# A change to a kernel

A Trainium2 kernel in Tile. Each change is traced through the code before it is run; then its result is given, and at the end why.

## The inputs

From the reference program:

~~~python
D_MODEL = 1024
BATCH = 1
SEQ = 1024
DEPTH = 2
GRID_W = 64
CTX_LEN = 256
N_MIXERS = 2
EPS = 1e-6
D_RNN = 1024
RG_BLOCKS = 8
RG_BLOCK = D_RNN // RG_BLOCKS
CONV_W = 4
CONV_LEFT = 2
RG_C = 8.0
DA_HEADS = 8
DA_HEAD_DIM = D_MODEL // DA_HEADS // 2
ROPE_THETA = 10000.0
Q_BLOCK = 128
N_EXPERTS = 32
N_GROUPS = 4
EXPERTS_PER_GROUP = N_EXPERTS // N_GROUPS
TOP_K = 2
D_EXPERT = 512
MOE_BLOCK = 128
kernel_name = 'hybrid_rglru_diffattn_groupmoe_block'
_drawn_inputs = setup_inputs
def setup_inputs(seed: int = 0) -> dict:
    key = jax.random.key(seed)
    ks = iter(jax.random.split(key, 40))
    f32 = jnp.float32
    nrm = lambda shape, sc: jax.random.normal(next(ks), shape, f32) * sc
    n_rg = (DEPTH + N_MIXERS - 1) // N_MIXERS
    n_da = DEPTH // N_MIXERS
    D = D_MODEL
    a8 = jax.random.uniform(next(ks), (n_rg, 2, D_RNN), f32, 0.9, 0.999)
    p = a8 ** (1.0 / RG_C)
    rg_lambda = jnp.log(p) - jnp.log1p(-p)
    return {
        'x': nrm((BATCH, SEQ, D), 1.0),
        'c': nrm((BATCH, D), 1.0),
        'ctx': nrm((BATCH, CTX_LEN, D), 1.0),
        'c_ctx': nrm((D,), 1.0),
        'w_mod': nrm((DEPTH, D, 6 * D), 0.5 * D ** -0.5),
        'b_mod': nrm((DEPTH, 6 * D), 0.02),
        'norm1_g': 1.0 + nrm((DEPTH, D), 0.05),
        'norm2_g': 1.0 + nrm((DEPTH, D), 0.05),
        'rg_w_in': nrm((n_rg, D, 2 * D_RNN), D ** -0.5),
        'rg_conv_w': nrm((n_rg, CONV_W, D_RNN), CONV_W ** -0.5),
        'rg_conv_b': nrm((n_rg, D_RNN), 0.02),
        'rg_gate_a_w': nrm((n_rg, 2, RG_BLOCKS, RG_BLOCK, RG_BLOCK), RG_BLOCK ** -0.5),
        'rg_gate_a_b': nrm((n_rg, 2, D_RNN), 0.02),
        'rg_gate_x_w': nrm((n_rg, 2, RG_BLOCKS, RG_BLOCK, RG_BLOCK), RG_BLOCK ** -0.5),
        'rg_gate_x_b': nrm((n_rg, 2, D_RNN), 0.02),
        'rg_lambda': rg_lambda,
        'rg_w_out': nrm((n_rg, D_RNN, D), D_RNN ** -0.5),
        'da_w_qkv': nrm((n_da, D, 3 * D), D ** -0.5),
        'da_lambda': nrm((n_da, 4, DA_HEAD_DIM), 0.1),
        'da_subln_g': 1.0 + nrm((n_da, 2 * DA_HEAD_DIM), 0.05),
        'da_w_o': nrm((n_da, D, D), D ** -0.5),
        'router_w': nrm((D, N_EXPERTS), D ** -0.5),
        'router_bias': nrm((N_EXPERTS,), 0.01),
        'moe_w_gate': nrm((DEPTH, N_EXPERTS, D, D_EXPERT), D ** -0.5),
        'moe_w_up': nrm((DEPTH, N_EXPERTS, D, D_EXPERT), D ** -0.5),
        'moe_w_down': nrm((DEPTH, N_EXPERTS, D_EXPERT, D), D_EXPERT ** -0.5),
        'final_g': 1.0 + nrm((D,), 0.05),
    }
def setup_inputs(seed=0):
    import zlib
    import numpy as np
    out = dict(_drawn_inputs(seed))
    spreads = {}
    factors = {'rg_gate_a_b': 6.961, 'rg_gate_x_b': 4.724, 'da_subln_g': 4.146}
    for name, (base, spread) in spreads.items():
        noise = np.random.default_rng([zlib.crc32(name.encode()), seed]).standard_normal(out[name].shape)
        drawn = base * np.exp(spread * noise) if base else spread * noise
        out[name] = __import__('jax').numpy.asarray(drawn.astype(out[name].dtype))
    for name, factor in factors.items():
        out[name] = (out[name] * factor).astype(out[name].dtype)
    return out
~~~

## The kernel

This version passes the check below. Parts that the changes do not touch are left out, as marked.

~~~python
import math
from contextlib import ExitStack
import numpy as np
import concourse.bass as bass
import concourse.tile as tile
from concourse import mybir
from concourse._compat import with_exitstack
from concourse.masks import make_identity
F32 = mybir.dt.float32
F32R = mybir.dt.float32r
I32 = mybir.dt.int32
AF = mybir.ActivationFunctionType
OP = mybir.AluOpType
AX = mybir.AxisListType
PSUM = bass.MemoryType.PSUM
DRAM = bass.MemoryType.DRAM
P = 128
D = 1024
KD = D // P
S = 1024
C = 256
T = S + C
E = 32
F = 512
KF = F // P
NB = 8
UL = 2 + C + 2 + S + 1
# ... lines 28 to 30 left out
BIG = 1.0e30
# ... lines 32 to 37 left out
NT = 3
NR = 6
HALF = P // 2
Q = P // 4
def hi_lo(nc, hi, lo, src):
    nc.scalar.copy(hi, src)
    nc.vector.tensor_tensor(lo, src, hi.bitcast(F32), OP.subtract)
def mm3(nc, ps, lh, ll, rh, rl, start, stop):
    nc.tensor.matmul(ps, lh, rh, start=start, stop=False)
    nc.tensor.matmul(ps, ll, rh, start=False, stop=False)
    nc.tensor.matmul(ps, lh, rl, start=False, stop=stop)
@with_exitstack
def model(ctx, tc, A, out, dbg=None, stop=None):
# ... lines 51 to 53 left out
    def pool(name, bufs=1, side=None, space=None):
        kw = {}
        if space is not None:
            kw["space"] = space
        if side is not None:
            kw["side"] = side
        return tc.alloc_tile_pool(name=name, bufs=bufs, reuse_waits="tile" if space is not DRAM else "pool", **kw)
    dram = pool("dram", space=DRAM)
    modd = [dram.tile([2, 6 * D], F32, name=f"modd{l}") for l in range(2)]
    hsyd = dram.tile([D - P, T], F32, name="hsyd")
    xd = dram.tile([T, D], F32, name="xd")
    xe = dram.tile([S, D], F32, name="xe")
    od = dram.tile([S, D], F32, name="od")
    h2d = [dram.tile([T, D], F32, name="h2d0"), dram.tile([S, D], F32, name="h2d1")]
    yd = [dram.tile([2 * T, D], F32, name="yd0"), dram.tile([2 * S, D], F32, name="yd1")]
    slotd = [dram.tile([E * T, 3], I32, name="slotd0"), dram.tile([E * S, 3], I32, name="slotd1")]
# ... lines 70 to 76 stand in the diff
    modp = pool("modp")
    vec = modp.tile([P, 104], F32, name="vec")
    crg = modp.tile([P, 16], F32, name="crg")
# ... lines 80 to 87 left out
    nc.sync.dma_start(crow[0:8, :], A["c"].rearrange("o (j p) -> (o j) p", p=P))
    nc.sync.dma_start(crow[8:16, :], A["c_ctx"].rearrange("(j p) -> j p", p=P))
    vrow = pb.tile([104, P], F32, name="vrow")
    for r0, src in ((72, A["rg_lambda"][0].rearrange("d (b p) -> (d b) p", p=P)),
                    (0, A["rg_conv_w"][0].rearrange("k (b p) -> (k b) p", p=P)),
                    (32, A["rg_conv_b"].rearrange("o (b p) -> (o b) p", p=P)),
                    (40, A["rg_gate_a_b"][0].rearrange("d (b p) -> (d b) p", p=P)),
                    (56, A["rg_gate_x_b"][0].rearrange("d (b p) -> (d b) p", p=P)),
# ... lines 96 to 195 left out
    for _ in range(4):
# ... lines 197 to 206 left out
    nc.scalar.activation(t0, t0, AF.Exp, scale=-1.0)
# ... lines 208 to 220 left out
    for _ in mod0:
# ... lines 222 to 236 left out
    raws = {}
    def w_raw(key, src):
        raw = rawp.tile([P, KD, P], F32, name="raw", bufs=2)
        nc.sync.dma_start(raw, src)
        raws[key] = raw
    ws = {}
    def w_split(key):
        raw = raws.pop(key)
        wh = wsp.tile([P, KD, P], F32R, name="wh", bufs=2)
        wl = wsp.tile([P, KD, P], F32R, name="wl", bufs=2)
# ... lines 247 to 282 left out
    def b_trans(t):
        pt = psA.tile([P, KD, P], F32, name="pt", tag="pt", bufs=2)
        transpose_tile(pt, xn.pop(t))
        ht_ps[t] = pt
    def b_evac(t):
        pt = ht_ps.pop(t)
        v = 1 if t < 2 else 0
        h = pb.tile([P, KD, P], F32, name="hT", bufs=3)
        if t % 3 == 2:
            for j in range(KD):
                nc.scalar.activation(h[:, j, :], pt[:, j, :], AF.Identity, bias=mcol[0][:, v, j:j + 1],
                                     scale=mcol[0][:, v, 8 + j:9 + j])
        else:
            wide = lambda a: mcol[0][:, v, a:a + KD].unsqueeze(2).to_broadcast([P, KD, P])
# ... lines 297 to 303 left out
    def proj_piece(ps, w, piece):
        c0, n = piece
        wh, wl = w
# ... lines 307 to 354 left out
    upad = pcp.tile([P, UL], F32, name="upad")
# ... lines 356 to 410 left out
    def recur_a(b, gts):
        uc = uts.pop(b)[0]
        ts = []
        for d in range(2):
# ... lines 415 to 418 left out
            col = slice(d * 8 + b, d * 8 + b + 1)
# ... lines 420 to 425 left out
    def recur_b(gts, ts):
        for d in range(2):
            nc.scalar.activation(ts[d], ts[d], AF.Sqrt)
# ... lines 429 to 444 left out
        nc.vector.tensor_tensor(gts[2], gts[2], gts[3], OP.add)
        return gts[2]
# ... lines 447 to 453 stand in the diff
        return evac
    def y_block(b):
        if b not in ys:
            proj(("y", b), "y", y_evac(b))
        y = ys.pop(b)
        hs = hss.pop(b)
        nc.vector.tensor_tensor(y[:, 0:C], y[:, 0:C], hs[:, 0:C], OP.mult)
        nc.vector.tensor_tensor(y[:, C:T], y[:, C:T], hs[:, XO:UO], OP.mult)
        if b + 1 < NB:
# ... lines 463 to 470 left out
    for b in range(NB - 1):
# ... lines 472 to 524 left out
    htp.release()
    if stop == "c":
        for p_ in (wsp, rawp, modp, const, dram):
            p_.release()
        return
    wsp.release()
    rawp.release()
    modp.release()
    con2 = pool("con2")
    ones = con2.tile([P, P], F32, name="ones")
    nc.gpsimd.memset(ones, 1.0)
    upper = con2.tile([P, P], F32, name="upper")
    nc.gpsimd.affine_select(upper, ones, pattern=[[1, P]], compare_op=OP.is_gt, fill=0.0, base=0,
                            channel_multiplier=-1)
    spacer = con2.tile([1, 1], F32, name="spacer")
    ie = con2.tile([P, E], F32, name="ie")
    nc.gpsimd.iota(ie.bitcast(I32), pattern=[[1, E]], base=0, channel_multiplier=0)
    nc.vector.tensor_scalar(ie, ie.bitcast(I32), 1.0 / 64.0, None, op0=OP.mult)
    rwt = con2.tile([P, KD, E], F32, name="rwt")
# ... lines 544 to 558 stand in the diff
        st = {}
        def weights_pool():
            st["mraw"] = pool("mraw")
            st["raws"] = [st["mraw"].tile([P, 2048], F32, name=f"wr{i}") for i in range(NR)]
        if head is None:
# ... lines 564 to 572 stand in the diff
        def bank(kind, bufs):
            if "ps" in st:
                return st["ps"].tile([P, 512], F32, name=kind, bufs=bufs)
            return head.ps.tile([P, 512], F32, name=kind, tag="m", bufs=3)
        def raw_tile():
            return pd.tile([P, D], F32, name="straw", bufs=3)
        xt, o, h2s, h2t, sts, scat = {}, {}, {}, {}, {}, []
        lgt = pd.tile([P, n, E], F32, name="lgt")
        def load(i):
            if i < n:
                sts[i] = prep(0, raw_tile(), bank, i)
                xt[i] = pd.tile([P, D], F32, name="xres", bufs=3)
                nc.sync.dma_start(xt[i], x_src(i))
        def split(i):
            if i < n:
                src = prep(3, sts[i], bank, i)
                sh = pd.tile([P, KD, P], F32R, name="sth", bufs=2)
                sl = pd.tile([P, KD, P], F32R, name="stl", bufs=2)
                for s_ in src:
                    k = slice(s_[0], s_[0] + s_[1].shape[1])
                    hi_lo(nc, sh[:, k, :], sl[:, k, :], s_[1])
                sts[i] = (sh, sl)
        def matmuls(i, h):
            if i >= n:
                return
            sh, sl = sts[i]
# ... lines 599 to 606 stand in the diff
            raw = pd.tile([P, D], F32, name=name, bufs=bufs)
            nc.sync.dma_start(raw, w_src[j * P:(j + 1) * P, :])
# ... lines 609 to 620 stand in the diff
        def rows_load():
            gt = raw_tile()
            nc.sync.dma_start(gt, A["norm2_g"][l].partition_broadcast(P))
            for v in sorted({variant(t) for t in range(n)}):
                g1 = pd.tile([P, D], F32, name=f"gate{v}", bufs=1)
                bcast_mod(g1, l, v, 2)
                g2, s2, _ = mod_rows(pd, l, v, 3, 4, "norm2_g", f"m{v}", gt)
                rows[v] = (g1, g2, s2)
            nc.vector.memset(macc, 0.0)
            nc.gpsimd.iota(row[:, :, :, 0], pattern=[[0, 2], [P, n]], base=0, channel_multiplier=1)
            nc.gpsimd.iota(row[:, :, :, 1], pattern=[[N, 2], [P, n]], base=0, channel_multiplier=1)
# ... lines 632 to 635 left out
            p = o.pop((i, h))
            nc.vector.tensor_tensor(p, p, rows[variant(i)][0][:, c], OP.mult)
            nc.vector.tensor_tensor(xt[i][:, c], p, xt[i][:, c], OP.add)
# ... lines 639 to 653 stand in the diff
            h2t[i] = pd.tile([P, D], F32, name="h2t", bufs=1).rearrange("p (j t) -> p j t", j=KD)
            for g in range(2):
                pt = bank("pt2", 2).rearrange("p (a b) -> p a b", a=4)
                for j in range(4):
                    k = 4 * g + j
                    nc.tensor.transpose(pt[:, j, :], h2[:, k * P:(k + 1) * P], ident)
                nc.scalar.copy(h2t[i][:, 4 * g:4 * g + 4, :], pt)
        def logits(i):
            dst = bank("lg", 1)[:, 0:E]
            t = h2t.pop(i)
            for j in range(KD):
                nc.tensor.matmul(dst, t[:, j, :], rwt[:, j, :], start=(j == 0), stop=(j == KD - 1))
            nc.scalar.copy(lgt[:, i, :], dst)
        picks = {}
        def router(a, m):
            mx = max(g[1] for g in groups)
            B3, B4 = [P, m, E], [P, 2, m, E]
# ... lines 671 to 720 left out
        def slots(a, m):
            oh, t4, ei, mt = picks.pop(a)
            B4 = [P, 2, m, E]
            rk = bank("rk", 1)
# ... lines 725 to 748 left out
        def pick(i):
            while due:
                slots(*due.pop())
            if i in ends:
                due.append(ends[i])
                router(*ends[i])
        if head is None:
# ... lines 756 to 765 left out
            split(1)
# ... lines 767 to 769 left out
            for i in range(n):
# ... lines 771 to 773 left out
                for c in range(3 * i, min(3 * i + 3, NR)):
                    w_chunk(l, st["raws"][c], c // 6, c % 6)
                matmuls(i + 1, 0)
                resid(i + 1, 0)
                if i > 0:
                    logits(i - 1)
                split(i + 2)
                matmuls(i + 1, 1)
# ... lines 782 to 788 stand in the diff
            load(0)
            head.second(0)
            for j in range(4):
                w_split(j)
            for i in range(1, n + 1):
                head.first(i, lambda: prep(1, sts[i - 1], bank, i - 1))
                prep(2, sts[i - 1], bank, i - 1)
# ... lines 796 to 804 left out
                if i > 3:
                    logits(i - 4)
                split(i - 1)
# ... lines 808 to 815 left out
                if i > 3:
                    pick(i - 4)
            head.close()
            st["ps"] = pool("psD", space=PSUM)
            weights_pool()
            for c in range(NR):
                w_chunk(l, st["raws"][c], c // 6, c % 6)
            matmuls(n - 1, 0)
            norm(n - 2)
# ... lines 825 to 830 stand in the diff
            trans(n - 2)
# ... lines 832 to 850 stand in the diff
            c0 = t * P + C if t < XT else (t - XT) * P
            for k in ([slice(0, KD - 1)] if t > 0 else [slice(0, KD - 2), slice(KD - 2, KD - 1)]):
                nc.sync.dma_start(v[:, k, :], hsyd.rearrange("(b p) t -> p b t", p=P)[:, k, c0:c0 + P])
            return raw
        c0 = t * P + C if t < XT else (t - XT) * P
        first = [(0, v[:, :KD - 1, :])] if t > 0 else [(0, v[:, :KD - 2, :]), (KD - 2, v[:, KD - 2:KD - 1, :])]
        return first + [(KD - 1, ylast[:, c0:c0 + P].unsqueeze(1))]
# ... lines 858 to 883 stand in the diff
                last.extend((xt[:, 0, :], xt[:, 1, :]))
        def split(e, c):
            if e < E:
# ... lines 887 to 893 stand in the diff
        xh = pm.tile([P, KD, P], F32R, name="xh")
        xl = pm.tile([P, KD, P], F32R, name="xl")
        xp = pm.tile([P, KD, P], F32R, name="xp")
        hm = pm.tile([P, F], F32, name="hm")
        um = pm.tile([HALF, F], F32, name="um")
        hh = pm.tile([P, KF, P], F32R, name="hh")
        hl = pm.tile([P, KF, P], F32R, name="hl")
        ym = pm.tile([P, D], F32, name="ym")
        curs = [[pm.tile([b - a, 3], I32, name=f"cur{i}_{a}") for a, b in ROWS] for i in range(2)]
        tabj = pm.tile([P, 1, 3], I32, name="tabj")
        p_x = ps.tile([P, KD, P], F32, name="p_x")
        p_g = ps.tile([P, F], F32, name="p_g")
        p_u = ps.tile([P, F], F32, name="p_u")
        p_h = ps.tile([P, KF, P], F32, name="p_h")
        p_y = ps.tile([P, 2, 512], F32, name="p_y")
        scat = []
        def gather(dst, idx):
            nc.gpsimd.indirect_dma_start(out=dst, out_offset=None, in_=h2d[l][0:N, :],
                                         in_offset=bass.IndirectOffsetOnAxis(ap=idx, axis=0),
                                         bounds_check=N - 1, oob_is_err=False)
# ... lines 914 to 958 left out
        def down(c):
            dh, dl = part(4 + c, 2)
            todo = [(j, h, slice(h * 512, h * 512 + 512)) for j in range(2) for h in range(2)]
            for j, h, n in todo:
                nc.tensor.matmul(p_y[:, h, :], hh[:, 2 * c + j, :], dh[:, j, n], start=(c == 0 and j == 0), stop=False)
                nc.tensor.matmul(p_y[:, h, :], hh[:, 2 * c + j, :], dl[:, j, n], start=False, stop=False)
            for j, h, n in todo:
                nc.tensor.matmul(p_y[:, h, :], hl[:, 2 * c + j, :], dh[:, j, n], start=False, stop=(c == 1 and j == 1))
        def scatter(src, idx):
            nc.gpsimd.memset(spacer, 0.0)
            si = nc.gpsimd.indirect_dma_start(out=yd[l][0:2 * N, :],
                                              out_offset=bass.IndirectOffsetOnAxis(ap=idx, axis=0),
                                              in_=src, in_offset=None, bounds_check=2 * N - 1, oob_is_err=False)
# ... lines 972 to 974 left out
        def count(tab, e, n, engines=None):
            kw = {} if engines is None else {"engines": engines}
# ... lines 977 to 982 stand in the diff
        def y_out(e):
            cur = curs[e % 2]
            nc.scalar.activation(ym, p_y.rearrange("p h n -> p (h n)"), AF.Copy, scale=cur[0][:, 2:3].bitcast(F32))
            scatter(ym[:HALF], cur[0][:HALF, 1:2])
            with tc.If(quarters[e] > 2):
                scatter(ym[HALF:HALF + Q], cur[1][:, 1:2])
                with tc.If(quarters[e] > 3):
                    scatter(ym[HALF + Q:], cur[2][:, 1:2])
        def take(e, tabs):
            for cur, tab in zip(curs[e % 2], tabs):
                nc.gpsimd.tensor_copy(cur, tab)
            if len(tabs) == 1:
                for cur, (a, b) in zip(curs[e % 2][1:], ROWS[1:]):
# ... lines 996 to 1002 stand in the diff
                    with tc.If(quarters[e] > 3):
                        gather(xb[HALF + Q:], t[2][:, e, 0:1])
# ... lines 1005 to 1011 stand in the diff
            for c in range(2):
                down(c)
            y_out(e)
# ... lines 1015 to 1021 stand in the diff
                        take(e, tab)
                    with small.Else():
                        if b + 1 < NT:
                            gather_if(e, b + 1)
                        gate_up_full()
                        take(e, tab)
# ... lines 1028 to 1050 stand in the diff
            if e > 0:
                split(e, 0)
# ... lines 1053 to 1061 stand in the diff
            if e > 0:
# ... lines 1063 to 1071 stand in the diff
                gate_up_full()
                blocks(e, 1, n4)
        h_t()
        for c in range(2):
# ... lines 1076 to 1081 stand in the diff
            nc.sync.dma_start(xfs[1], A["final_g"].partition_broadcast(P))
            return pm, last + xfs[:2]
# ... lines 1084 to 1094 stand in the diff
    psE = pool("psE", space=PSUM)
    wqkv = A["da_w_qkv"][0].rearrange("(j p) n -> p j n", p=P)
    qkvw = {}
    qraw = {}
    def qkv_load(h):
        for s_ in range(3):
            for k in range(2):
                raw = pw.tile([P, 4, P], F32, name="qraw", bufs=6)
                c0 = s_ * D + h * P
                nc.sync.dma_start(raw, wqkv[:, k * 4:(k + 1) * 4, c0:c0 + P])
                qraw[(h, s_, k)] = raw
    def qkv_split(h, eng):
        wh = pw.tile([P, KD, 384], F32R, name="qwh", bufs=1)
        wl = pw.tile([P, KD, 384], F32R, name="qwl", bufs=1)
        for s_ in range(3):
            for k in range(2):
                sl = (slice(None), slice(k * 4, k * 4 + 4), slice(s_ * P, s_ * P + P))
                raw = qraw.pop((h, s_, k))
                nc.scalar.copy(wh[sl], raw)
                eng.tensor_tensor(wl[sl], raw, wh[sl].bitcast(F32), OP.subtract)
        qkvw[h] = (wh, wl)
    cost = pa.tile([P, XT, HD], F32, name="cost")
    sint = pa.tile([P, XT, HD], F32, name="sint")
    nc.sync.dma_start(cost, A["rope_cos"].rearrange("(t p) d -> p t d", p=P))
    nc.sync.dma_start(sint, A["rope_sin"].rearrange("(t p) d -> p t d", p=P))
    nlam = pq.tile([P, 1], F32, name="nlam")
    ssq = con3.tile([P, XT, HEADS], F32, name="ssq")
    sub = con3.tile([P, 1], F32, name="sub")
    nc.sync.dma_start(sub, A["da_subln_g"].rearrange("o p -> p o"))
    nc.vector.tensor_scalar(sub, sub, 1.0 - LAMBDA_INIT, None, op0=OP.mult)
    lvp = pw.tile([P, 4, P], F32, name="qraw", bufs=6).rearrange("p a b -> p (a b)")
    lv = lvp[:, 0:4 * HD].rearrange("p (a d) -> p a d", a=4)
    nc.sync.dma_start(lvp[:, 0:4 * HD], A["da_lambda"][0].rearrange("a d -> (a d)").partition_broadcast(P))
    lp = lvp[:, 4 * HD:6 * HD].rearrange("p (a d) -> p a d", a=2)
    ls = pe_.tile([P, 2], F32, name="ls")
    nc.vector.tensor_tensor(lp, lv[:, 0::2, :], lv[:, 1::2, :], OP.mult)
# ... lines 1131 to 1136 stand in the diff
        KT.append(pl.tile([P, 2, T], F32R, name=f"KT{i}"))
        KL.append(pl.tile([P, T], F32R, name=f"KL{i}"))
        KC.append(pl.tile([P, C], F32R, name=f"KC{i}"))
        V.append((pq if i == 0 else pl).tile([P, TT, P], F32, name=f"V{i}"))
    kv_tiles(pa, 0)
    QS = {}
    QK = {}
    def qkv(h, t, pp, tag, nb):
        wh, wl = qkvw[h]
# ... lines 1146 to 1148 left out
        for j in range(KD):
            mm3(nc, acc[:, :n], hth[:, j, tc_], htl[:, j, tc_], wh[:, j, c0:c0 + n], wl[:, j, c0:c0 + n],
                j == 0, j == KD - 1)
        nc.scalar.copy(V[h % 2][:, t, :], acc[:, n - P:n])
        qk = pa.tile([P, 4, 2, HD], F32, name="qk", bufs=3)
# ... lines 1154 to 1169 left out
    def qk_t(h, t, pp, tag, nb):
        qk = QK.pop((h, t))
        b = h % 2
        pt = pp.tile([P, 4, P], F32, name="qkt", tag=tag, bufs=nb)
        tc_ = slice(t * P, (t + 1) * P)
        for i in range(0 if t < XT else 2, 4):
            nc.tensor.transpose(pt[:, i, :], qk[:, i, :, :].rearrange("p a d -> p (a d)"), ident)
        if t < XT:
            qs = pq.tile([P, 2, P], F32R, name="QS", bufs=9)
            QS[(h, t)] = qs
            nc.scalar.copy(qs, pt[:, 0:2, :])
        nc.scalar.copy(KT[b][:, :, tc_], pt[:, 2:4, :])
        def low():
            if t < XT:
                nc.vector.tensor_tensor(qs[HD:P, 0, :], pt[HD:P, 0, :], qs[HD:P, 0, :].bitcast(F32), OP.subtract)
                nc.vector.tensor_tensor(qs[0:HD, 1, :], pt[0:HD, 1, :], qs[0:HD, 1, :].bitcast(F32), OP.subtract)
                nc.vector.tensor_tensor(KL[b][0:HD, tc_], pt[0:HD, 2, :], KT[b][0:HD, 0, tc_].bitcast(F32), OP.subtract)
            else:
                nc.vector.tensor_tensor(KC[b][:, (t - XT) * P:(t - XT + 1) * P], pt[:, 2, :],
                                        KT[b][:, 0, tc_].bitcast(F32), OP.subtract)
            nc.vector.tensor_tensor(KL[b][HD:P, tc_], pt[HD:P, 3, :], KT[b][HD:P, 1, tc_].bitcast(F32), OP.subtract)
# ... lines 1191 to 1200 stand in the diff
        ey[t] = pe_.tile([P, D], F32, name="cy0", bufs=5)
        ez[t] = pe_.tile([P, D], F32, name="cy1", bufs=2)
        nc.sync.dma_start(ey[t], yd[0][t * P:(t + 1) * P, :])
        nc.sync.dma_start(ez[t], yd[0][T + t * P:T + (t + 1) * P, :])
    def e_load_x(t):
        ex[t] = pe_.tile([P, D], F32, name="cx", bufs=3)
        nc.sync.dma_start(ex[t], xd[t * P:(t + 1) * P, :])
    def e_sum(t, eng):
        eng.tensor_tensor(ey[t], ey[t], ez.pop(t), OP.add)
    def e_scale(t):
        nc.vector.tensor_tensor(ey[t], ey[t], grow[0 if t < XT else 1], OP.mult)
        if t == XT - 1:
            e_gate(1)
    def e_add(t, eng):
        eng.tensor_tensor(ex[t], ex[t], ey[t], OP.add)
# ... lines 1216 to 1229 left out
    def e_evac(t):
        pt = hps.pop(t)
        v = 0 if t < XT else 1
        h = eh[t].rearrange("p (j t) -> p j t", j=KD)
        for j in range(KD):
            nc.scalar.activation(h[:, j, :], pt[:, j, :], AF.Identity, bias=mcol[1][:, v, j:j + 1],
                                 scale=mcol[1][:, v, 8 + j:9 + j])
        nc.scalar.copy(hth[:, :, t * P:(t + 1) * P], h)
    def e_low(t):
        h = eh.pop(t).rearrange("p (j t) -> p j t", j=KD)
        c = slice(t * P, (t + 1) * P)
        nc.vector.tensor_tensor(htl[:, :, c], h, hth[:, :, c].bitcast(F32), OP.subtract)
    def on(t, f, *args):
# ... lines 1243 to 1251 stand in the diff
    e_root(0)
    e_load_y(2)
    e_load_x(2)
# ... lines 1255 to 1272 left out
    for t in range(TT):
        on(t + 5, e_load_y)
        on(t + 4, e_load_x)
# ... lines 1276 to 1287 left out
    psE.release()
    pe_.release()
    pf = pool("pf")
    kv_tiles(pf, 1)
# ... lines 1292 to 1298 stand in the diff
    flat = sc_.rearrange("p h t -> p (h t)")
    SP = [[(0, 512), (512, 512), (1024, 256)], [(0, 256), (256, 512), (768, 512)]]
    stat = {}
    ots = {}
    def scores(h, i, late=None):
        b = h % 2
        qs = QS.pop((h, i))
        def piece(half, k, first):
            c0, n = SP[half][k]
            o = flat[:, half * T + c0:half * T + c0 + n]
# ... lines 1309 to 1322 left out
    def softmax(h, i):
        st = pf.tile([P, 8], F32, name="st", bufs=3)
# ... lines 1325 to 1331 left out
    def weigh(h, i):
        st = stat[(h, i)]
# ... lines 1334 to 1336 left out
    def w_t():
        for g in range(3):
            n = 4 if g < 2 else 2
            pt = psF.tile([P, 4, P], F32, name="wtp", tag="m", bufs=3)
# ... lines 1341 to 1344 left out
    def p_v(h, i):
        st = stat.pop((h, i))
# ... lines 1347 to 1398 left out
    class last_head:
        ps = psF
        @staticmethod
        def first(i, more=None):
            if i < XT:
                step(HEADS - 1, i, more)
            else:
                w_t()
# ... lines 1407 to 1415 stand in the diff
                weigh(HEADS - 1, i)
            if i == 0:
                rsqrt_alu(pf, ssq[:, :, 0:HEADS - 1], ssq[:, :, 0:HEADS - 1], XT * (HEADS - 1), "ors", P)
        @staticmethod
        def close():
            psF.release()
            pf.release()
            pq.release()
    def st1(step, raw, bank, t):
        h = HEADS - 1
        c = h * P
        if step == 0:
            nc.sync.dma_start(raw[:, 0:c], od[t * P:(t + 1) * P, 0:c])
            return raw
        if step == 1:
            for k in range(h):
                d = slice(k * P, (k + 1) * P)
                nc.scalar.activation(raw[:, d], raw[:, d], AF.Copy, scale=ssq[:, t, k:k + 1])
            return
        if step == 2:
            rsqrt_alu(con3, ssq[:, t, h:], ssq[:, t, h:], 1, "orl", P)
            nc.vector.tensor_scalar(raw[:, c:], ots.pop(t), ssq[:, t, h:], None, op0=OP.mult)
            return
        res = []
        for g in range(2):
            pt = bank("pt2", 2).rearrange("p (a b) -> p a b", a=4)
            for j in range(4):
                k = 4 * g + j
                nc.tensor.transpose(pt[:, j, :], raw[:, k * P:(k + 1) * P], ident)
# ... lines 1445 to 1451 stand in the diff
    for t in range(XT):
        y0 = pz.tile([P, D], F32, name="cy0", bufs=XT)
        y1 = pz.tile([P, D], F32, name="cy1", bufs=XT)
# ... lines 1455 to 1512 left out
~~~

## The check

Each version is built for the chip and then run in the instruction-level simulator with its race detector on. The run must end, and the outputs must be finite and agree with the reference within bounds. A version can fail by a data race, a semaphore race, a deadlock, NaN or inf, wrong values, a read of memory that it has not written, or a refusal by the build. The simulator fills memory that was never written with NaN and refuses most reads of bytes that still belong to an earlier tile. Tile gives a tile its slot at its first write; tiles of one tag take their slots in the order in which the code first writes them, while other ready work may be reordered; a deadlock over slots is found when the kernel is built.

## Change 1, to the kernel above

~~~diff
--- before.py
+++ after.py
@@ -70,7 +70,7 @@
     const = pool("const")
     ident = const.tile([P, P], F32, name="ident")
     make_identity(nc, ident)
-    yp = pool("yp", side="right")
+    wide = const.tile([P, T], F32, name="wide")
     htp = pool("ht", side="right")
     hth = htp.tile([P, KD, T], F32R, name="hth")
     htl = htp.tile([P, KD, T], F32R, name="htl")
@@ -447,7 +447,7 @@
     hss = {}
     ys = {}
     def y_evac(b):
-        ys[b] = upad[:, 0:T] if b == NB - 2 else yp.tile([P, T], F32, name="y")
+        ys[b] = upad[:, 0:T] if b == NB - 2 else wide
         def evac(i, ps):
             c0, n = PIECES[i]
             nc.scalar.activation(ys[b][:, c0:c0 + n], ps[:, :n], AF.Gelu_apprx_tanh)
@@ -544,15 +544,54 @@
     nc.sync.dma_start(rwt, A["router_w"].rearrange("(j p) e -> p j e", p=P))
     rbt = con2.tile([P, E], F32, name="rbt")
     nc.sync.dma_start(rbt, A["router_bias"].partition_broadcast(P))
-    nblk = con2.tile([P, E], I32, name="nblk")
-    nq = con2.tile([P, E], I32, name="nq")
+    nblk = con2.tile([1, E], I32, name="nblk")
+    nq = con2.tile([1, E], I32, name="nq")
+    perm = con2.tile([1, E], I32, name="perm")
+    pmat = con2.tile([E, E], F32, name="pmat")
+    turn = con2.tile([E, 4, 2, 4], F32, name="turn")
+    for b in range(2):
+        for s_ in range(4):
+            r0, up = (8 if s_ > 1 else 0) + 7 * b, b == 0
+            if s_ % 2:
+                r0, up = 31 - r0, not up
+            nc.gpsimd.iota(turn[:, :, b, s_].bitcast(I32), pattern=[[1 if up else -1, 4]], base=r0, channel_multiplier=0)
+    nc.vector.tensor_copy(turn, turn.bitcast(I32))
+    ecol = con2.tile([E, 1], F32, name="ecol")
+    nc.gpsimd.iota(ecol.bitcast(I32), pattern=[[0, 1]], base=0, channel_multiplier=1)
+    nc.vector.tensor_copy(ecol, ecol.bitcast(I32))
+    tie = con2.tile([E, E + 1], F32, name="tie")
+    nc.vector.tensor_copy(tie[:, 0:E], ie[0:E])
+    nc.vector.tensor_scalar(tie[:, E:], ecol, 1.0 / 64.0, None, op0=OP.mult)
+    for e, v in ((0, -BIG), (1, BIG)):
+        nc.vector.memset(tie[:, e:e + 1], v)
+        nc.vector.tensor_scalar(pmat[:, 0:1], ecol, float(e), v, op0=OP.is_equal, op1=OP.mult)
+        nc.vector.tensor_tensor(tie[:, E:], tie[:, E:], pmat[:, 0:1], OP.add)
     def w_chunk(l, raw, e, c):
+        at = (lambda w: w[l][e]) if isinstance(e, int) else (
+            lambda w: w[l][bass.ds(e, 1)].rearrange("o k n -> (o k) n"))
         if c < 4:
-            w = A["moe_w_gate" if c % 2 == 0 else "moe_w_up"][l][e, (c // 2) * 512:(c // 2) * 512 + 512, :]
+            w = at(A["moe_w_gate" if c % 2 == 0 else "moe_w_up"])[(c // 2) * 512:(c // 2) * 512 + 512, :]
             nc.sync.dma_start(raw.rearrange("p (j f) -> p j f", j=4), w.rearrange("(p j) f -> p j f", p=P))
         else:
-            w = A["moe_w_down"][l][e].rearrange("(p j) n -> p j n", p=P)[:, (c - 4) * 2:(c - 4) * 2 + 2, :]
+            w = at(A["moe_w_down"]).rearrange("(p j) n -> p j n", p=P)[:, (c - 4) * 2:(c - 4) * 2 + 2, :]
             nc.sync.dma_start(raw.rearrange("p (j n) -> p j n", j=2), w)
+    def turns(macc, ct, cu):
+        nc.tensor.matmul(ct[0:E, 0:E], ones[:, 0:E], macc, start=True, stop=True)
+        nc.tensor.matmul(ct[0:E, E:E + 1], macc, ones[:, 0:1], start=True, stop=True)
+        key = con2.tile([E, E + 1], F32, name="key", bufs=1)
+        col = con2.tile([E, 2], F32, name="kcol", bufs=1)
+        nc.vector.tensor_tensor(key, ct[0:E, 0:E + 1], tie, OP.subtract)
+        nc.vector.tensor_copy(col[:, 0:1], ct[0:E, E:E + 1])
+        nc.vector.tensor_scalar(pmat, key[:, 0:E], key[:, E:], None, op0=OP.is_gt)
+        nc.vector.tensor_reduce(col[:, 1:2], pmat, AX.X, OP.add)
+        nc.vector.tensor_scalar(pmat, turn.rearrange("e a b s -> e (a b s)"), col[:, 1:2], None, op0=OP.is_equal)
+        nc.tensor.matmul(cu[0:1, 0:E], col[:, 0:1], pmat, start=True, stop=True)
+        nc.tensor.matmul(cu[0:1, E:2 * E], ecol, pmat, start=True, stop=True)
+        nc.vector.tensor_scalar(nq, cu[0:1, 0:E], 31.0, None, op0=OP.add)
+        nc.vector.tensor_scalar(nq, nq, 5, None, op0=OP.arith_shift_right)
+        nc.vector.tensor_copy(perm, cu[0:1, E:2 * E])
+        nc.vector.tensor_scalar(nblk, cu[0:1, 0:E], 127.0, None, op0=OP.add)
+        nc.vector.tensor_scalar(nblk, nblk, 7, None, op0=OP.arith_shift_right)
     def post_mixer(l, N, variant, prep, w_src, x_src, x_dst, groups, w_col=None, head=None):
         n = N // P
         rsqrt = rsqrt_alu
@@ -564,9 +603,8 @@
             weights_pool()
         else:
             head.first(0)
-        wop = pool("wop", side="right")
-        wh = wop.tile([P, KD, D], F32R, name="woh")
-        wl = wop.tile([P, KD, D], F32R, name="wol")
+        gup = pool("gup", side="right")
+        parts = [(gup.tile([P, 2 * D], F32R, name=f"wh{i}"), gup.tile([P, 2 * D], F32R, name=f"wl{i}")) for i in range(4)]
         pd = pool("pd", side="right")
         if head is None:
             st["ps"] = pool("psD", space=PSUM)
@@ -599,8 +637,11 @@
             c = slice(h * 512, h * 512 + 512)
             o[i, h] = bank("o", 4)
             for j in range(KD):
-                mm3(nc, o[i, h], sh[:, j, :], sl[:, j, :], wh[:, j, c], wl[:, j, c], j == 0, j == KD - 1)
+                wh, wl = w_part(j)
+                mm3(nc, o[i, h], sh[:, j, :], sl[:, j, :], wh[:, c], wl[:, c], j == 0, j == KD - 1)
         wraw = {}
+        def w_part(j):
+            return [w[:, (j % 2) * D:(j % 2 + 1) * D] for w in parts[j // 2]]
         def w_load(j):
             name, bufs = [("h2", 2), ("h2", 2), ("xres", 3), ("xres", 3), ("h2t", 1), ("gate0", 1), ("gm0", 1),
                           ("sm0", 1)][j]
@@ -609,12 +650,17 @@
             wraw[j] = raw
         def w_split(j):
             raw = wraw.pop(j)
+            wh, wl = w_part(j)
             if w_col is None:
-                hi_lo(nc, wh[:, j, :], wl[:, j, :], raw)
+                hi_lo(nc, wh, wl, raw)
             else:
-                nc.scalar.activation(wh[:, j, :], raw, AF.Copy, scale=w_col)
-                nc.vector.scalar_tensor_tensor(wl[:, j, :], raw, w_col, wh[:, j, :].bitcast(F32), op0=OP.mult,
-                                               op1=OP.subtract)
+                nc.scalar.activation(wh, raw, AF.Copy, scale=w_col)
+                nc.vector.scalar_tensor_tensor(wl, raw, w_col, wh.bitcast(F32), op0=OP.mult, op1=OP.subtract)
+        def e_hi(c):
+            nc.scalar.copy(parts[c][0], st["raws"][c])
+        def e_lo(c, eng):
+            eng.tensor_tensor(parts[c][1], st["raws"][c], parts[c][0].bitcast(F32), OP.subtract)
+            w_chunk(l, st["raws"][(6 + c) % NR], 1, c)
         rows = {}
         macc = pd.tile([P, E], F32, name="macc")
         row = pd.tile([P, 2, n, 4], I32, name="row")
@@ -639,15 +685,21 @@
         def norm(i):
             _, g2, s2 = rows[variant(i)]
             x1 = xt.pop(i)
-            nc.gpsimd.dma_start(x_dst(i), x1)
             h2 = pd.tile([P, D], F32, name="h2", bufs=2)
             ss = pd.tile([P, 1], F32, name="ss2", bufs=2)
             nc.scalar.activation(h2, x1, AF.Square, accum_out=ss)
+            if i == n - 1:
+                e_hi(0)
+                e_hi(1)
+                e_lo(0, nc.gpsimd)
+            nc.gpsimd.dma_start(x_dst(i), x1)
             rstd = pd.tile([P, 1], F32, name="rstd2", bufs=2)
             rsqrt(pd, rstd, ss, 1, "r2")
             nc.vector.scalar_tensor_tensor(h2, x1, rstd, g2, op0=OP.mult, op1=OP.mult)
             nc.vector.tensor_tensor(h2, h2, s2, OP.add)
             nc.gpsimd.dma_start(h2d[l][i * P:(i + 1) * P, :], h2)
+            if i == n - 1:
+                e_lo(1, nc.gpsimd)
             h2s[i] = h2
         def trans(i):
             h2 = h2s.pop(i)
@@ -782,7 +834,6 @@
                 if i > 0:
                     pick(i - 1)
                 trans(i)
-            logits(n - 1)
         else:
             for j in range(KD):
                 w_load(j)
@@ -825,6 +876,7 @@
             resid(n - 1, 0)
             trans(n - 3)
             logits(n - 3)
+            pick(n - 3)
             matmuls(n - 1, 1)
             resid(n - 1, 1)
             norm(n - 1)
@@ -832,19 +884,15 @@
             logits(n - 2)
             pick(n - 2)
             trans(n - 1)
-            logits(n - 1)
+        e_hi(2)
+        e_lo(2, nc.vector)
+        logits(n - 1)
         pick(n - 1)
         pick(n)
-        ct = bank("rk", 1)
-        nc.tensor.matmul(ct[:, :E], ones, macc, start=True, stop=True)
-        nc.vector.tensor_scalar(nq, ct[:, :E], 31.0, None, op0=OP.add)
-        nc.vector.tensor_scalar(nq, nq, 5, None, op0=OP.arith_shift_right)
-        nc.vector.tensor_scalar(nblk, ct[:, :E], 127.0, None, op0=OP.add)
-        nc.vector.tensor_scalar(nblk, nblk, 7, None, op0=OP.arith_shift_right)
+        turns(macc, bank("rk", 1), bank("lg", 1))
         st["ps"].release()
         pd.release()
-        wop.release()
-        return st["mraw"], st["raws"]
+        return st["mraw"], st["raws"], gup, parts
     def st0(step, raw, ps, t):
         v = raw.rearrange("p (b t) -> p b t", b=KD)
         if step == 0:
@@ -858,26 +906,44 @@
     def x_in(t):
         return A["x"][0, t * P:(t + 1) * P, :] if t < XT else A["ctx"][0, (t - XT) * P:(t - XT + 1) * P, :]
     mraw = post_mixer(0, T, lambda t: 0 if t < XT else 1, st0, A["rg_w_out"][0], x_in,
-                      lambda t: xd[t * P:(t + 1) * P, :], [(0, 4), (4, 3), (7, 3)])
-    yp.release()
-    def moe(l, N, mraw, raws, keep=False):
+                      lambda t: xd[t * P:(t + 1) * P, :], [(0, 4), (4, 4), (8, 2)])
+    def moe(l, N, mraw, raws, gup, parts, keep=False):
         last = []
-        gup = pool("gup", side="right")
+        gup2 = pool("gup2", side="right")
         pm = pool("pm")
         ps = pool("psM", space=PSUM)
         ROWS = ((0, P), (HALF, HALF + Q), (HALF + Q, P))
         tabs = [[pm.tile([b - a, E, 3], I32, name=f"tab{j}_{a}") for a, b in ROWS[:1 if j else 3]] for j in range(NT)]
+        rtab = [pm.tile([P, E, 3], I32, name=f"rtab{j}") for j in range(NT)]
+        ctab = [pm.tile([P, 3, E], F32, name=f"ctab{j}") for j in range(NT)]
+        ttab = [pm.tile([E, 3, P], F32, name=f"ttab{j}") for j in range(NT)]
         def tab_load(j):
-            nc.gpsimd.dma_start(tabs[j][0], slotd[l][j * P * E:(j + 1) * P * E, :].rearrange("(p e) c -> p e c", e=E))
+            nc.gpsimd.dma_start(rtab[j], slotd[l][j * P * E:(j + 1) * P * E, :].rearrange("(p e) c -> p e c", e=E))
+        def tab_t(j):
+            nc.vector.tensor_copy(ctab[j][:, 0:2, :], rtab[j][:, :, 0:2].rearrange("p e c -> p c e"))
+            nc.vector.tensor_copy(ctab[j][:, 2, :], rtab[j][:, :, 2].bitcast(F32))
+            pt = (p_g, p_u, p_h.rearrange("p k t -> p (k t)"))[j][0:E, 0:3 * P].rearrange("e (c p) -> e c p", c=3)
+            for c in range(3):
+                nc.tensor.transpose(pt[:, c, :], ctab[j][:, c, :], ident)
+            nc.vector.tensor_copy(ttab[j], pt)
+        def tab_turn(j):
+            pt = p_y[:, j % 2, 0:3 * E].rearrange("p (c e) -> p c e", c=3)
+            for c in range(3):
+                nc.tensor.matmul(pt[:, c, :], ttab[j][:, c, :], pmat, start=True, stop=True)
+            nc.vector.tensor_copy(tabs[j][0][:, :, 0:2], pt[:, 0:2, :].rearrange("p c e -> p e c"))
+            nc.vector.tensor_copy(tabs[j][0][:, :, 2].bitcast(F32), pt[:, 2, :])
             for tab, (a, b) in zip(tabs[j][1:], ROWS[1:]):
                 nc.vector.tensor_copy(tab, tabs[j][0][a:b])
-        xfs = [pm.tile([P, D], F32, name=f"xf{i}") for i in range(3)]
+        xfs = [pm.tile([P, D], F32, name=f"xf{i}") for i in range(2)] + [wide[:, 0:D]]
         xes = [pm.tile([P, D], F32, name=f"xe{i}") for i in range(2)]
-        parts = [(gup.tile([P, 2048], F32R, name=f"wh{i}"), gup.tile([P, 2048], F32R, name=f"wl{i}")) for i in range(6)]
+        parts = parts + [(gup2.tile([P, 2 * D], F32R, name=f"wh{i}"), gup2.tile([P, 2 * D], F32R, name=f"wl{i}"))
+                         for i in (4, 5)]
         def load(e, c):
             raw = raws[(6 * e + c) % NR]
             if e < E:
-                w_chunk(l, raw, e, c)
+                if e not in who:
+                    who[e] = count(perm, e, E - 1, (mybir.EngineType.SP,))
+                w_chunk(l, raw, who[e], c)
             elif keep and c < N // (2 * P):
                 xt = raw.rearrange("p (a d) -> p a d", a=2)
                 nc.sync.dma_start(xt, xd[2 * c * P:2 * (c + 1) * P, :].rearrange("(a p) d -> p a d", p=P))
@@ -887,7 +953,7 @@
                 k = 6 * e + c
                 hi, lo = parts[c]
                 nc.scalar.copy(hi, raws[k % NR])
-                (nc.vector if c < 4 else nc.gpsimd).tensor_tensor(lo, raws[k % NR], hi.bitcast(F32), OP.subtract)
+                (nc.vector if c < 4 or e == E - 1 else nc.gpsimd).tensor_tensor(lo, raws[k % NR], hi.bitcast(F32), OP.subtract)
                 load((k + NR) // 6, (k + NR) % 6)
         def part(c, j):
             return [w.rearrange("p (j f) -> p j f", j=j) for w in parts[c]]
@@ -977,6 +1043,7 @@
             return nc.values_load(tab[0:1, e:e + 1], min_val=0, max_val=n,
                                   skip_runtime_bounds_check_because="an expert has at most N tokens", **kw)
         quarters = {}
+        who = {1: 1}
         def know(e):
             if e < E:
                 quarters[e] = count(nq, e, N // Q, (mybir.EngineType.Pool,))
@@ -996,7 +1063,7 @@
                     nc.vector.tensor_copy(cur, tabs[0][a:b])
         def first_block(e):
             if e < E:
-                t, xb = tabs[0], xfs[e % 3]
+                t, xb = table(e, 0), xfs[e % 3]
                 gather(xb[:HALF], t[0][:HALF, e, 0:1])
                 with tc.If(quarters[e] > 2):
                     gather(xb[HALF:HALF + Q], t[1][:, e, 0:1])
@@ -1005,7 +1072,7 @@
         def gather_if(e, b):
             if e < E:
                 with tc.If(quarters[e] > 4 * b):
-                    gather(xes[e % 2], tabs[b][0][:, e, 0:1])
+                    gather(xes[e % 2], table(e, b)[0][:, e, 0:1])
         def next_block(e, xb):
             h_t()
             x_t(xb)
@@ -1015,7 +1082,7 @@
         def blocks(e, b, n4):
             with tc.If(n4 > 4 * b):
                 if b < NT:
-                    tab = [t[:, e, :] for t in tabs[b]]
+                    tab = [t[:, e, :] for t in table(e, b)]
                     next_block(e, xes[e % 2])
                     with tc.If(n4 <= 4 * b + 2) as small:
                         gate_up_half()
@@ -1028,23 +1095,29 @@
                         blocks(e, b + 1, n4)
                 else:
                     with tc.For_i(b, count(nblk, e, N // P), 1) as j:
-                        nc.gpsimd.dma_start(tabj[:, 0, :], slotd[l].rearrange("(j p e) c -> j p e c", e=E, p=P)[
-                            bass.ds(j, 1), :, e, :].rearrange("o p c -> (o p) c"))
+                        me = count(perm, e, E - 1, (mybir.EngineType.Pool,))
+                        nc.gpsimd.dma_start(tabj, slotd[l].rearrange("(j p e) c -> j p e c", e=E, p=P)[
+                            bass.ds(j, 1), :, bass.ds(me, 1), :].rearrange("o p e c -> (o p) e c"))
                         gather(xes[e % 2], tabj[:, 0, 0:1])
                         next_block(e, xes[e % 2])
                         gate_up_full()
                         take(e, [tabj[:, 0, :]])
-        for e in range(3):
-            know(e)
-        for xb in xfs + xes:
+        for j in range(NT):
+            tab_load(j)
+        for xb in xfs[:2]:
             nc.vector.memset(xb, 0.0)
-        tab_load(0)
+        raw0 = [rtab[0]] + [pm.tile([Q, 2, 3], I32, name=f"raw0_{a}") for a, _ in ROWS[1:]]
+        for t, (a, b) in zip(raw0[1:], ROWS[1:]):
+            nc.vector.tensor_copy(t, rtab[0][a:b, 0:2, :])
+        table = lambda e, j: tabs[j] if e > 1 else raw0 if j == 0 else [rtab[j]]
+        know(0)
         first_block(0)
+        know(1)
         first_block(1)
-        for j in range(1, NT):
-            tab_load(j)
-        for c in range(4):
-            split(0, c)
+        know(2)
+        split(0, 3)
+        for j in range(NT):
+            tab_t(j)
         for e in range(E):
             n4 = count(nq, e, N // Q)
             know(e + 3)
@@ -1053,9 +1126,18 @@
                 h_t()
             x_t(xfs[e % 3])
             if e == 0:
+                for c in range(4, 6):
+                    split(0, c)
+                for xb in xfs[2:] + xes:
+                    nc.vector.memset(xb, 0.0)
                 gather_if(0, 1)
+            if e == 1:
+                for j in range(NT):
+                    tab_turn(j)
+                first_block(2)
             gather_if(e + 1, 1)
-            first_block(e + 2)
+            if e > 0:
+                first_block(e + 2)
             if e > 0:
                 for c in range(1, 4):
                     split(e, c)
@@ -1063,9 +1145,10 @@
                 down(0)
                 down(1)
                 y_out(e - 1)
-            take(e, [t[:, e, :] for t in tabs[0]])
-            for c in range(4, 6):
-                split(e, c)
+            take(e, [t[:, e, :] for t in table(e, 0)])
+            if e > 0:
+                for c in range(4, 6):
+                    split(e, c)
             with tc.If(n4 <= 2) as small:
                 gate_up_half()
             with small.Else():
@@ -1076,6 +1159,7 @@
             down(c)
         y_out(E - 1)
         ps.release()
+        gup2.release()
         gup.release()
         if keep:
             bcast_mod(xfs[0], l, 0, 5)
@@ -1084,11 +1168,11 @@
         pm.release()
     moe(0, T, *mraw)
     mraw[0].release()
+    pw = pool("pw", side="right")
+    pa = pool("pa", side="right")
     htp = pool("ht1", side="right")
     hth = htp.tile([P, KD, T], F32R, name="hth")
     htl = htp.tile([P, KD, T], F32R, name="htl")
-    pa = pool("pa", side="right")
-    pw = pool("pw", side="right")
     con3 = pool("con3")
     pq = pool("pq")
     pe_ = pool("pe")
@@ -1131,6 +1215,7 @@
     nc.vector.tensor_reduce(ls, lp, AX.X, OP.add)
     nc.scalar.activation(ls, ls, AF.Exp)
     nc.vector.tensor_tensor(nlam, ls[:, 1:2], ls[:, 0:1], OP.subtract)
+    nc.scalar.activation(ls, ls, AF.Sqrt)
     nc.vector.tensor_scalar(nlam, nlam, -LAMBDA_INIT, None, op0=OP.add)
     KT, KL, KC, V = [], [], [], []
     def kv_tiles(pl, i):
@@ -1191,10 +1276,10 @@
         return low
     grow = {}
     def e_gate(v):
-        grow[v] = pe_.tile([P, D], F32, name="grow", bufs=1)
+        grow[v] = wide[:, 0:D]
         bcast_mod(grow[v], 0, v, 5)
+    qkv_load(0)
     e_gate(0)
-    qkv_load(0)
     qkv_split(0, nc.vector)
     ex, ey, ez, er, hps, eh = {}, {}, {}, {}, {}, {}
     def e_load_y(t):
@@ -1243,9 +1328,9 @@
         if 0 <= t < TT:
             return f(t, *args)
     e_load_x(0)
+    e_load_x(1)
     e_load_y(0)
     e_load_y(1)
-    e_load_x(1)
     e_sum(0, nc.vector)
     e_scale(0)
     e_add(0, nc.vector)
@@ -1292,7 +1377,7 @@
     qkv_load(1)
     qkv_split(1, nc.vector)
     psF = pool("psF", space=PSUM)
-    p1 = pf.tile([P, T], F32, name="p1")
+    p1 = wide
     p2 = pf.tile([P, T], F32, name="p2")
     wT = pf.tile([P, TT, P], F32, name="wT")
     sc_ = psF.tile([P, 2, T], F32, name="sc")
@@ -1407,9 +1492,9 @@
                 more()
                 p_v(*prev.pop())
             if i == 0:
+                htp.release()
+                pa.release()
                 pw.release()
-                pa.release()
-                htp.release()
         @staticmethod
         def second(i):
             if i < XT:
@@ -1445,7 +1530,7 @@
             res.append((4 * g, pt))
         return res
     mraw = post_mixer(1, S, lambda t: 0, st1, A["da_w_o"][0], lambda t: xe[t * P:(t + 1) * P, :],
-                      lambda t: xd[t * P:(t + 1) * P, :], [(0, 4), (4, 3), (7, 1)], sub, last_head)
+                      lambda t: xd[t * P:(t + 1) * P, :], [(0, 4), (4, 2), (6, 2)], sub, last_head)
     pm, (*xlast, gz, fg) = moe(1, S, *mraw, keep=True)
     pz = pool("pz")
     zy = []
~~~

### Trace

1. The hunks in order.
   - `yp` goes; `wide` [P, T] in `const` takes the `y` role.
   - `nblk`, `nq` shrink to [1, E]; `perm`, `pmat`, `turn`, `ecol`, `tie` are added; `w_chunk` accepts a register expert; `turns` is new.
   - `wop` becomes `gup` with four hi/lo pairs of [P, 2048]; `w_part`, `e_hi`, `e_lo` are added.
   - `norm(n - 1)` splits expert 0's chunks 0 and 1; `pick(n - 3)` is added; `logits(n - 1)` moves; `turns` uses banks `rk` and `lg`.
   - Groups change to (0,4),(4,4),(8,2) and (0,4),(4,2),(6,2).
   - `moe` gains `gup2`, `rtab`, `ctab`, `ttab`, `tab_t`, `tab_turn`, `raw0`, `table`, `who`, and `xfs[2] = wide[:, 0:D]`.
   - The order of `pw`, `pa`, `htp` is reversed; a spare `Sqrt` on `ls` is added; `grow` and `p1` become `wide`.

2. Is `turn` a permutation? The position is 8a + 4b + s. For b=0 the ranks are 0..3, 31..28, 8..11, 23..20; for b=1 they are 7..4, 24..27, 15..12, 16..19. All 32 ranks occur once. Position 0 holds rank 0 and position 1 holds rank 31.

3. Do positions 0 and 1 hold experts 0 and 1, as the preloads assume? `tie` column 0 is -BIG, so key = count + 1e30, the top; column 1 is +BIG, the bottom. The per-row column `tie[:, E:]` gets e/64 plus the same ∓BIG, so a key equals itself after rounding and `is_gt` is false on the diagonal. Expert 0 has rank 0 and expert 1 has rank 31. The others differ by e/64 with integer counts, so no ties remain. `who = {1: 1}` and `w_chunk(..., 1, c)` agree.

4. PSUM in `turns`: two `start=True` matmuls go to one bank, at columns 0:32 and 32:33. The Trainium skill states that first_mm clears bits over the bank, not data; neither group accumulates later, so both results stand. `cu` is the same case. `tensor_tensor(key, ct, tie)` has one PSUM input, which is allowed. Shapes: `col[:, 0:1]` is K=32, M=1 against `pmat` [32, 32], giving [1, 32] as `nq` and `perm` need. `nblk` and `nq` are read through `tab[0:1, e:e + 1]` only, so one row suffices in the printed lines.

5. Weights reuse: `e_hi(0)` writes `parts[0][0]`, which holds the projection weight of rows j=0,1. Its last readers are `matmuls(n - 1, ·)`, and `norm(n - 1)` needs `resid(n - 1, 1)`, which pops their results, so they come earlier in code and Tile orders the overwrite. `raws` is filled before: in the head path `weights_pool()` and its `w_chunk` loop stand before `norm(n - 1)`; in the other path chunks go out at i = 0 and 1. `e_lo(c)` then reloads `raws[(6 + c) % 6] = raws[c]` after reading it. Chunks 0,1,2 are split there, 3 before the loop, 4 and 5 at e == 0. Each `split(0, c)` calls `load(1, c)`, so expert 1 has six chunks loaded.

6. For e ≥ 2, `load` creates `who[e]` on SP by `count(perm, e, E - 1, (SP,))`. Trip e=1: `split(1, 0)` calls `load(2, 0)`, at the loop's top level and not inside an `If`, so the register dominates all six loads. The last: `load(32, c)` skips that branch. The dynamic slice `[bass.ds(e, 1)]` merged by "o k n -> (o k) n" has the form the old `slotd` access already used. In `For_i` the new `me` is loaded on Pool, the engine issuing that DMA, and `tabj` [P, 1, 3] matches "(o p) e c".

7. Tables: `rtab` is in expert order and `tabs` in position order. `table(e, j)` gives `rtab`/`raw0` for e = 0, 1 and `tabs` from 2. First reads of `tabs`: at e=1, `first_block(2)` and `gather_if(2, 1)`, both behind `tab_turn`. `raw0[1:]` is [32, 2, 3], indexed with e ≤ 1. Trip e=0 reads `rtab[1]` for `gather_if(0, 1)` and `gather_if(1, 1)`. `first_block(2)` moves from e=0 to e=1, before e=2's `x_t(xfs[2])`; `first_block(3)` writes `xfs[0]` after e=0's `x_t`. `quarters[2]` and `quarters[3]` exist by then.

8. `xfs[2]` and `xes` are no longer set to zero first. Is anything gathered before? Their memset stands at e == 0 directly before `gather_if(0, 1)`, and `xfs[2]` is first gathered at e=1. No unwritten read.

9. `tab_t` borrows `p_g`, `p_u`, `p_h` (384 fp32 columns of 512) before the loop's first `gate_up`. `tab_turn` borrows `p_y` at e=1; the `down(0)` of expert 0's last block is emitted after it, and the sum of each earlier block in `blocks` is read by its own `y_out` before it, so no live sum is overwritten. The product `ttab`ᵀ·`pmat` gives [P, E] with column q equal to the expert at position q. Indices are below 2^24, so fp32 holds them.
   Could an unfilled slot's third column decode to NaN and spread through the matmul? The fill of `slotd` is in lines left out; nothing printed gives a NaN pattern, so no fault rests on it.

10. Lifetimes of `wide`. `y`: the old pool had one buffer, so new y's waited for old readers; now code order must do so. In `y_block`, a y not already in `ys` is evacuated, multiplied, then used; any early projection and the store are in left-out lines. Block 6 goes to `upad`, so block 7 does not overlap it. If the block 7 y remains in `wide` as `ylast`, its readers are in `post_mixer(0)`, before the memset. Then `grow[0]`, `grow[1]` (after `e_scale(XT - 1)`), `p1` and layer 1's `xfs[2]` follow one another in code. The returned list uses `xfs[:2]` only. `b_evac`'s `wide` lambda is local to that function.

11. Pools: right stack `gup`, `pd`, then `gup2`; releases are `pd`, `gup2`, `gup`. `pw`, `pa`, `htp` are released as `htp`, `pa`, `pw`. Both are in stack order.

12. Space in `moe`, bytes per partition: `gup`+`gup2` 98304, `raws` 49152, printed `pm` about 49800, `wide` 5120, `ident` 512, `con2` about 3500: roughly 206400 of about 212992. That is over 5 KiB clear. Phase E grows by about 1.75 KiB (5120 for `wide` and 768 in `con2` in, 4096 out); that total cannot be formed from the printed lines.

13. Router groups: layer 1 ends are 3, 5, 7. The loop reaches `pick(4)`, the new `pick(5)` follows `logits(5)`, then picks 6, 7, 8. Layer 0 ends are 3, 7, 9, with each logits ahead. `macc` is complete before `turns`. The `Sqrt` on `ls` follows its last read.

14. Weighing: no printed line gives a fault. The riskiest new access is the permuted table read at e=1, closed by `tab_turn` standing ahead of `first_block(2)` and `table` returning `rtab` below 2. Remaining doubts are the unseen `slotd` fill, the unseen y interleaving and phase E space. The forecast is a pass.

Verdict before the run: it passes the check (chance of passing: 76 in 100).

### Result

The version passed the check.

## Why change 1 passed

A near version produced NaN or inf:

~~~text
NonfiniteError: yd1_68 has 131072 nan elements, 100%
~~~

From that version to this one (the hunks that bear on the fault; 11 others are left out):

~~~diff
--- before.py
+++ after.py
@@ -871,4 +877,5 @@
             trans(n - 3)
             logits(n - 3)
+            pick(n - 3)
             matmuls(n - 1, 1)
             resid(n - 1, 1)
~~~

The easiest break is layer 1's regrouping to `[(0, 4), (4, 2), (6, 2)]`. A group is routed only when `pick(i)` meets `if i in ends`; the groups end at 3, 5 and 7. In the head path the loop's `pick(i - 4)` stops at `pick(4)` for n = 8, and the older tail holds only `pick(n - 2)`, `pick(n - 1)` and `pick(n)`, that is 6, 7 and 8. The old groups ended at 3, 6 and 7, so nothing was missed there. The added `pick(n - 3)`, after `logits(n - 3)`, is `pick(5)`.

The near version has the new groups but not that line. Its `router(4, 2)` never runs, so tiles 4 and 5 (tokens 512 to 767) get no slots and no expert scatters their rows into `yd[1]`. The message fits: 131072 is 128 rows of 1024, one whole tile, 100% NaN, in `yd1` and not `yd0`. Layer 0 takes the other path, whose `pick(i - 1)` visits tiles 0 to 8 of its 10, and the shared `pick(n - 1)` after it visits tile 9. That the failing read is tile 4 or 5 is likely; the message names no rows. The rule comes from the code, with the check's NaN fill of unwritten memory.

The trace in hindsight. The forecast was right. Step 13 decided it: it lists ends 3, 5, 7 and "the new `pick(5)` follows `logits(5)`", which is exactly what the near version lacks. Recounts agree: the `turn` ranks cover 0 to 31 once, and the space sum stays about 6 KiB below the usable space of about 208 KiB. Step 14 named the permuted table read as the riskiest place, while the near run shows the group ends to be the place that broke. Steps 9, 10 and 12 left open the `slotd` fill, the early `y` projection and the phase E space, and step 13 rested on the left-out building of `ends`; the pass settles these for the simulator, while the chip was not run.

To carry over. When a change moves the boundaries of groups processed at certain tile indices, list every index that the loop and the hand-written tail actually visit, in each path, and check that every group's end is among them.
